# A change to a kernel

A Trainium2 kernel in raw Bass. Each change is traced through the code before it is run; then its result is given, and at the end why.

## The inputs

From the reference program:

~~~python
D_MODEL = 1024
BATCH = 1
SEQ = 256
DEPTH = 2
CTX_LEN = 256
GRID_W = 64
N_EVEN = (DEPTH + 1) // 2
N_ODD = DEPTH // 2
EPS = 1e-6
NEG_INF = -1e30
ATT_HEADS = 8
ATT_KV_HEADS = 2
ATT_GROUP = ATT_HEADS // ATT_KV_HEADS
ATT_HEAD_DIM = 64
WINDOW = 128
ATT_BLOCK = 128
ROPE_BASE = 10000.0
DN_HEADS = 8
DN_HEAD_DIM = 64
DN_WIDTH = DN_HEADS * DN_HEAD_DIM
DN_CONV = 5
DN_CHUNK = 64
HYB_SPLITS = (ATT_HEADS * ATT_HEAD_DIM, ATT_KV_HEADS * ATT_HEAD_DIM, ATT_KV_HEADS * ATT_HEAD_DIM,
              3 * DN_WIDTH, DN_WIDTH, 2 * DN_HEADS, 2 * DN_HEADS)
HYB_IN = sum(HYB_SPLITS)
HYB_MIX = ATT_HEADS * ATT_HEAD_DIM + DN_WIDTH
SSM_D_INNER = 2 * D_MODEL
SSM_HEAD_DIM = 64
SSM_HEADS = SSM_D_INNER // SSM_HEAD_DIM
SSM_GROUPS = 4
SSM_STATE = 128
SSM_CONV = 5
SSM_CHUNK = 128
SSM_CONV_DIM = SSM_D_INNER + 2 * SSM_GROUPS * SSM_STATE
SSM_SPLITS = (SSM_D_INNER, SSM_CONV_DIM, 2 * SSM_HEADS)
SSM_IN = sum(SSM_SPLITS)
FFN_DIM = 2816
FFN_CONV = 3
f32 = jnp.float32
~~~

The reference program's inputs, by name, type and shape:

~~~text
x: float32 [1, 256, 1024]
c: float32 [1, 1024]
ctx: float32 [1, 256, 1024]
c_ctx: float32 [1024]
mod_w: float32 [2, 1024, 6144]
mod_b: float32 [2, 6144]
norm_mix_g: float32 [2, 1024]
norm_ffn_g: float32 [2, 1024]
ffn_up: float32 [2, 1024, 5632]
ffn_conv: float32 [2, 3, 5632]
ffn_down: float32 [2, 2816, 1024]
hyb_w_in: float32 [1, 1024, 2848]
hyb_w_out: float32 [1, 1024, 1024]
att_sink: float32 [1, 8]
dn_conv: float32 [1, 5, 1536]
dn_a_log: float32 [1, 2, 8]
dn_dt_bias: float32 [1, 2, 8]
dn_norm_g: float32 [1, 64]
ssm_w_in: float32 [1, 1024, 5184]
ssm_conv: float32 [1, 5, 3072]
ssm_a_log: float32 [1, 2, 32]
ssm_dt_bias: float32 [1, 2, 32]
ssm_d: float32 [1, 32]
ssm_norm_g: float32 [1, 2048]
ssm_w_out: float32 [1, 2048, 1024]
final_g: float32 [1024]
~~~

## The kernel

This version passes the check below. Parts that the changes do not touch are left out, as marked.

~~~python
from contextlib import ExitStack
import numpy as np
import concourse.bass as bass
from concourse import mybir
ALU = mybir.AluOpType
ACT = mybir.ActivationFunctionType
AXX = mybir.AxisListType.X
F32 = mybir.dt.float32
F32R = mybir.dt.float32r
P = 128
D = 1024
KD = D // P
LC = 256
LL = 256
T = LC + LL
GRID_W = 64
EPS = 1e-6
NEG = -1e30
AH, AKV, HD = 8, 2, 64
# ... lines 20 to 22 left out
DNC = 64
# ... lines 24 to 29 left out
SH = SI // 64
# ... lines 31 to 46 left out
COL = {}
# ... lines 48 to 53 left out
def constants():
# ... lines 55 to 67 left out
    up = np.where(p[None, :] > p[:, None], NEG, 0.0)
# ... lines 69 to 85 left out
    step = np.ones((P, T))
    step[:, ::SC] = 0.0
    last, first = np.zeros((P, P)), np.zeros((P, P))
# ... lines 89 to 94 left out
class Tally:
    def __init__(self, sem):
        self.sem, self.base = sem, 0
    def at(self, n):
        return self.base + n
    def end(self, n):
        self.base += n
    def take(self, n):
        self.base += n
        return Mark(self.sem, self.base - n)
class Mark:
    def __init__(self, sem, base):
        self.sem, self.base = sem, base
    def at(self, n):
        return self.base + n
def take(tallies, counts):
    return tuple(t.take(n) for t, n in zip(tallies, counts))
class Chain:
    def __init__(self, sem):
        self.sem, self.n = sem, 0
    def link(self, eng, ins):
        self.n += 1
        ins.then_inc(self.sem, 1)
        eng.wait_ge(self.sem, self.n)
# ... lines 119 to 121 left out
        self.plan, self.need, self.total, self.issued = [], [], [0, 0], 0
        self.kinds = {"split": 0, "mod": 0, "extra": 0}
    def add(self, kind, parts):
        g = len(self.plan)
        self.plan.append((kind, self.kinds[kind], parts))
        self.kinds[kind] += 1
        self.total[g % 2] += 16 * len(parts)
        self.need.append(self.total[g % 2])
        return g
class Core:
    pass
def hyb_loads(k, w):
    r = w.rearrange("(k p) n -> p k n", p=P)
    s = k.stream
    first = None
    for a in range(2):
        parts = [((par * P, P), r[:, :, (4 * par + 2 * a) * HD:(4 * par + 2 * a) * HD + P]) for par in range(2)]
        g = s.add("split", parts)
        first = g if first is None else first
# ... lines 141 to 144 left out
            s.add("split", [((0, 2 * P), r[:, :, c0 + 2 * P * h:c0 + 2 * P * h + 2 * P])])
    return first
def col_loads(k, w, c0, c1, width=2 * P):
    r = w.rearrange("(k p) n -> p k n", p=P)
# ... lines 149 to 155 stand in the diff
        if c < len(first):
            slots.append(first[c])
# ... lines 158 to 168 stand in the diff
    slots = []
    for s in range(n_slots):
        ahead = [k.stream.add("extra", parts) for parts in extra] if s == n_slots - 1 else None
        slots.append(k.stream.add("split", [("rows", None, r[s])]))
    return slots, ahead
def att_row_loads(k, w, extra):
    slots = []
    for half in (1, 0):
        parts = []
        for par in range(2):
            rows = w[4 * par * HD:(4 * par + 4) * HD, half * 512:half * 512 + 512]
            parts.append(("rows4", par, rows.rearrange("(k p) n -> p k n", p=HD)))
# ... lines 181 to 183 left out
    ahead = [k.stream.add("extra", parts) for parts in extra]
# ... lines 185 to 192 left out
def issue_loads(k, sp, upto):
    s = k.stream
    upto = min(upto, len(s.plan))
    while s.issued < upto:
        g = s.issued
        kind, n, parts = s.plan[g]
        if g >= 2:
# ... lines 200 to 206 left out
            else:
                sp.wait_ge(k.mod_used.sem, m + 1)
        for part in parts:
            if part[0] in ("rows", "rows4"):
                dst = s.raw[:, g % 2, :].rearrange("p (k n) -> p k n", k=4 if part[0] == "rows4" else 2)
                if part[1] is not None:
                    dst = dst[part[1] * HD:part[1] * HD + HD]
                src = part[2]
            else:
                (c0, w), src = part
                dst = s.raw[:, g % 2, :].rearrange("p (k n) -> p k n", k=KD)[:, :, c0:c0 + w]
            sp.dma_start(dst, src).then_inc(s.landed[g % 2], 16)
        s.issued += 1
def await_load(k, eng, g):
    eng.wait_ge(k.stream.landed[g % 2], k.stream.need[g])
def split_hi(k, act, g, width=None):
# ... lines 223 to 227 left out
    act.activation(hi, raw, ACT.Copy).then_inc(k.hi_done.sem, 1)
# ... lines 229 to 237 left out
        ins = act.activation(split_heads(k.whi, n, h, j), raw_heads(k, g, h, j), ACT.Copy)
# ... lines 239 to 245 left out
        ins = dve.tensor_tensor(split_heads(k.wlo, n, h, j), raw_heads(k, g, h, j), split_heads(k.whi, n, h, j).bitcast(F32), ALU.subtract)
# ... lines 247 to 261 left out
    ins = act.activation(k.whi[:, n % 2, w], k.stream.raw[:, g % 2, w], ACT.Copy)
# ... lines 263 to 270 left out
    ins = dve.tensor_tensor(k.wlo[:, n % 2, w], k.stream.raw[:, g % 2, w], k.whi[:, n % 2, w].bitcast(F32), ALU.subtract)
# ... lines 272 to 279 left out
    ins = dve.tensor_tensor(k.wlo[:, n % 2, w], k.stream.raw[:, g % 2, w], k.whi[:, n % 2, w].bitcast(F32), ALU.subtract)
    if h == 1:
        ins.then_inc(k.lo_done.sem, 1)
def extra_hi(k, act, g):
    await_load(k, act, g)
    act.activation(k.xhi[:, k.stream.plan[g][1] % 2, :], k.stream.raw[:, g % 2, :], ACT.Copy).then_inc(k.x_hi_done.sem, 1)
def extra_lo(k, dve, g):
    await_load(k, dve, g)
    e = k.stream.plan[g][1]
    dve.wait_ge(k.x_hi_done.sem, k.x_hi_done.at(e + 1))
    dve.tensor_tensor(k.xlo[:, e % 2, :], k.stream.raw[:, g % 2, :], k.xhi[:, e % 2, :].bitcast(F32), ALU.subtract).then_inc(k.x_lo_done.sem, 1)
def view(k, slot, width):
    if width is None:
# ... lines 293 to 298 stand in the diff
    return k.mod_early_last[half][:, :, :] if g == 3 else k.mod_early[g][:, 4 * half:4 * half + 4, :]
def mod_products(k, pe, m):
    g, half = divmod(m, 2)
    n = mod_batch(g)
    i, last = MOD_BATCHES[n].index(g), len(MOD_BATCHES[n]) - 1
    if g < len(k.mod_early):
        pe.wait_ge(k.mod_in[g], 32)
        w = early_half(k, g, half)
    else:
        load = k.mod_load[m]
        await_load(k, pe, load)
        w = k.stream.raw[:, load % 2, :].rearrange("p (k n) -> p k n", k=4)
    if half == 0 and i == 0 and n > 0:
        pe.wait_ge(k.mod_out, n)
    c = 14 - 2 * i
    for j in range(4):
# ... lines 315 to 320 stand in the diff
def mod_turn(k, pe, n):
    pe.wait_ge(k.mod_rowed, n + 1)
    w = 2 * len(MOD_BATCHES[n])
    for j in range(4):
        mm = pe.matmul(k.pb[7][:, w * j:w * j + w], k.modrow[:, j * P:j * P + P], k.pick[:, 0:w], start=True, stop=True)
    mm.then_inc(k.mod_turned, 1)
def mod_bias(k, dve, n):
# ... lines 328 to 338 stand in the diff
        c = COL["norm_mix_g"] + 4 * r
        gb = k.par[:, c:c + 4].rearrange("p (m s) -> p m s", s=1).to_broadcast([P, 4, 2])
        k.vchain.link(dve, dve.scalar_tensor_tensor(out=k.gain[:, 0, 0, 4 * r:4 * r + 4, :], in0=k.mod[:, 0, 8 + 4 * r:12 + 4 * r, :],
                                                    scalar=1.0, in1=gb, op0=ALU.add, op1=ALU.mult))
        return
    for which, at in enumerate((2, 8)):
        if i <= at < i + ng:
# ... lines 346 to 348 left out
            k.vchain.link(dve, dve.scalar_tensor_tensor(out=k.gain[:, layer, which, :, :], in0=k.mod[:, layer, 4 * at:4 * at + KD, :],
                                                        scalar=1.0, in1=gb, op0=ALU.add, op1=ALU.mult))
def stage_start(k, a, hT, lT, first, xtok, rows, crow, sq, r, xnorm):
    nc = k.nc
    with ExitStack() as st:
# ... lines 354 to 381 left out
        def load_mod(eng, g):
            for half in range(2):
                r = a["mod_w"][0].rearrange("(h k p) n -> h p k n", k=4, p=P)[half]
                eng.dma_start(early_half(k, g, half), r[:, :, g * 512:g * 512 + 512]).then_inc(k.mod_in[g], 16)
# ... lines 386 to 395 left out
        def _(pool):
            pool.memset(k.condpad[:, :, :], 0.0).then_inc(k.s_set, 1)
            pool.memset(k.ones[:, :], 1.0).then_inc(k.s_set, 1)
# ... lines 399 to 404 left out
        def _(act):
# ... lines 406 to 409 left out
            for t, parts in enumerate(ROWS):
                at = 0
                for name, cnt in parts:
# ... lines 413 to 415 left out
                    elif name == "dn_norm_g":
                        for half in range(2):
                            act.dma_start(rows[at:at + 1, t, half * HD:half * HD + HD], a["dn_norm_g"]).then_inc(k.s_rows, 16)
# ... lines 419 to 433 left out
            act.activation(k.condpad[:, :, 14:16].rearrange("p k s -> p s k"),
                           k.pb[6][:, 0:16].rearrange("p (s k) -> p s k", s=2), ACT.Silu).then_inc(k.s_cond, 1)
# ... lines 436 to 443 left out
            act.activation(r[:, :], k.pb[6][:, 0:P], ACT.Sqrt, bias=k.eps[:, 0:1], scale=1.0 / D).then_inc(root_done.sem, 1)
            act.wait_ge(k.s_rows, 16 * k.n_rows)
            act.activation(k.dncol[32:48, 2:3], k.dncol[32:48, 0:1], ACT.Exp).then_inc(k.s_exp, 1)
            act.activation(k.smcol[0:2 * SH, 2:3], k.smcol[0:2 * SH, 0:1], ACT.Exp).then_inc(k.s_exp, 1)
            mod_row(k, act, 0)
            query_hi(k, act, first, 0, k.x_hi_done.sem)
            def high(c):
                act.wait_ge(hl_done.sem, hl_done.at(c + 1))
                act.wait_ge(h_done.sem, h_done.at(c + 1))
                act.activation(hT[:, c, :], h(c), ACT.Copy).then_inc(hi_done.sem, 1)
            act.wait_ge(hl_done.sem, hl_done.at(1))
            for c in range(KD):
# ... lines 456 to 462 left out
                act.activation(h(c)[:, 0:LC], xn(c)[:, 0:LC], ACT.Identity, bias=k.mod[:, 0, c, 0:1],
                               scale=k.gain[:, 0, 0, c, 0:1]).then_inc(h_done.sem, 1)
# ... lines 465 to 470 left out
        def _(pe):
# ... lines 472 to 490 left out
            pe.wait_ge(k.s_cond, 1)
# ... lines 492 to 502 left out
            pe.matmul(head_bank[:, 0:AH + SH], k.ones[0:1, :], k.sinkrow[0:1, :], start=True, stop=True).then_inc(k.s_turn.sem, 1)
# ... lines 504 to 530 left out
        def _(dve):
# ... lines 532 to 551 left out
            for c in range(KD):
                if c == 4:
                    low(3)
                    dve.wait_ge(k.hi_done.sem, k.stream.plan[first][1] + 1)
                    query_lo(k, dve, first, 1, k.lo_done.sem)
                    normed(4)
                    dve.wait_ge(k.s_exp, 2)
# ... lines 559 to 572 left out
            dve.wait_ge(k.hi_done.sem, k.stream.plan[first + 1][1] + 1)
# ... lines 574 to 585 left out
        mm = pe.matmul(out, wh, xh, start=(start and n == 0), stop=False)
# ... lines 587 to 589 left out
        mm = pe.matmul(out, wl, xh, start=False, stop=(stop and n == last))
    return mm
def conv_taps(k, dve, acc, bank, w, taps, n_seg):
    half = taps // 2
# ... lines 594 to 600 left out
        ins = dve.scalar_tensor_tensor(out=ao, in0=bo, scalar=w(j), in1=ao, op0=ALU.mult, op1=ALU.add)
# ... lines 602 to 608 left out
        mm = pe.matmul(out[par * HD:par * HD + HD, :], bc(one, [n, HD]), rows, start=True, stop=True)
# ... lines 610 to 612 left out
def stage_hyb_attention(k, a, d, g0, hT, lT, qkvT, zT, gt, attq, cath, catl):
# ... lines 614 to 616 left out
    with ExitStack() as st:
        def sb(name, shape, dt=F32):
            return st.enter_context(nc.sbuf_tensor(name, shape, dt))
# ... lines 620 to 632 left out
        step = rt[:, :, :].rearrange("p a n -> p (a n)")[0:16, :]
# ... lines 634 to 654 left out
        NP = 16
# ... lines 656 to 674 left out
        def _(pe):
            def gemm(i, half):
# ... lines 677 to 686 left out
                mm = split_matmuls(pe, k.pb[i % 2][0:w, :], [
                    (wh[:, kk, m * P:m * P + w], wl[:, kk, m * P:m * P + w], hT[:, kk, :], lT[:, kk, :]) for kk in range(4 * half, 4 * half + 4)],
                    start=(half == 0), stop=(half == 1), frees=k.w_used.sem if half == 0 and m == 0 and s > 0 else None)
# ... lines 690 to 806 left out
        def _(act):
# ... lines 808 to 811 left out
            def gates():
# ... lines 813 to 885 left out
        def _(dve):
# ... lines 887 to 916 left out
            def gates(i):
# ... lines 918 to 1018 left out
class RowGemm:
    def __init__(self, k, layer, gate, g, n_slots, pairs_of, t0, up=None, opens=False, ynorm=None, parts=1):
# ... lines 1021 to 1024 left out
        self.up, self.opens, self.ynorm = up, opens, ynorm
# ... lines 1026 to 1031 left out
    def pe(self, pe, after=None, first=0):
        k, n = self.k, self.n
        for s in range(first, self.n_slots):
# ... lines 1035 to 1037 left out
            if self.up is not None:
                pe.wait_ge(self.up.gl_done.sem, self.up.gl_done.at(2 * s + 2))
# ... lines 1040 to 1047 left out
            if s == 0 and self.ynorm is not None:
                early, late = (0, 1, 2, 4, 5, 6), (3, 7)
# ... lines 1050 to 1057 left out
            elif s < self.n_slots - 1:
                for q in range(2):
                    for m in (0, 1, 2, 3, 6, 7, 4, 5) if s == 0 and self.up is not None and self.up.paired else range(KD):
                        if s == 0 and q == 0 and m >= 4 and self.up is not None:
                            i = next(i for i in range(2 * KF - 4, 2 * KF) if self.up.bank_at(i) == ROW_BANKS[m])
                            pe.wait_ge(self.up.conv_done.sem, self.up.conv_done.at(i + 1))
                        if s == 0 and q == 0 and m == 3 and self.up is not None and self.up.mods is not None:
                            pe.wait_ge(k.mod_out, mod_batch(self.up.mods // 2) + 1)
# ... lines 1066 to 1103 left out
class OutProduct(RowGemm):
# ... lines 1105 to 1117 left out
    def pe_rest(self, pe, out, after):
        k = self.k
        ctx, lat = slice(0, LC), slice(LC, T)
# ... lines 1121 to 1141 left out
        self.delta(pe, 2, ctx, frees=k.w_used.sem)
# ... lines 1143 to 1145 left out
        self.pe(pe, after, first=3)
class Squares:
    def __init__(self, k, row, sq, acc, sq_done, acc_done):
        self.k, self.row, self.sq, self.acc, self.sq_done, self.acc_done = k, row, sq, acc, sq_done, acc_done
# ... lines 1150 to 1155 left out
    def dve_add(self, dve, j):
# ... lines 1157 to 1159 left out
        first = self.sq[:, 0, :] if j == 1 else self.acc[:, :]
        dve.tensor_tensor(self.acc[:, :], first, self.sq[:, j % 2, :], ALU.add).then_inc(self.acc_done.sem, 1)
# ... lines 1162 to 1166 left out
class Norm:
# ... lines 1168 to 1185 left out
    def act_root(self, act):
        k, rows = self.k, 32 * self.nt
        act.wait_ge(self.sum_done.sem, self.sum_done.at(1))
        act.activation(self.r[0:rows, :], self.sum_bank[0:rows, 0:P], ACT.Sqrt, bias=k.eps[0:rows, 0:1],
                       scale=1.0 / D).then_inc(self.root_done.sem, 1)
# ... lines 1191 to 1263 left out
class PartNorm:
# ... lines 1265 to 1276 left out
    def part(self, x, p, c):
# ... lines 1278 to 1280 left out
    def acc(self, p):
# ... lines 1282 to 1286 left out
    def act_carry(self, act, m):
        row = self.row
        act.wait_ge(row.out_done.sem, row.out_done.at(m + 1))
        act.activation(self.tmp(m), row.bank(m)[:, row.cols(1)], ACT.Copy,
                       scale=self.k.mod[:, row.layer, row.gate * KD + m, self.seg(1):self.seg(1) + 1]).then_inc(self.tmp_done.sem, 1)
# ... lines 1292 to 1304 left out
    def pool_add(self, pool, p, j):
# ... lines 1306 to 1308 left out
        first = self.sq(KD * p) if j == 1 else self.acc(p)
        pool.tensor_tensor(self.acc(p), first, self.sq(KD * p + j), ALU.add).then_inc(self.acc_done.sem, 1)
# ... lines 1311 to 1324 left out
    def act_root(self, act, p):
        k, rows = self.k, 32 * self.nt
        act.wait_ge(self.sum_done.sem, self.sum_done.at(p + 1))
        act.activation(self.b.pr[0:rows, p, :], k.pb[ROW_BANKS[0]][0:rows, 0:P], ACT.Sqrt, bias=k.eps[0:rows, 0:1],
                       scale=1.0 / D).then_inc(self.root_done.sem, 1)
# ... lines 1330 to 1352 left out
    def act_hi(self, act, n):
# ... lines 1354 to 1356 left out
        act.activation(self.part(self.hT, p, c), self.xn(n), ACT.Identity,
                       bias=k.mod[:, self.layer, 3 * self.which * KD + c, s:s + 1]).then_inc(self.hi_done.sem, 1)
    def dve_lo(self, dve, n):
# ... lines 1360 to 1362 left out
        dve.scalar_tensor_tensor(out=self.part(self.lT, p, c), in0=self.xn(n), scalar=k.mod[:, self.layer, 3 * self.which * KD + c, s:s + 1],
                                 in1=self.part(self.hT, p, c).bitcast(F32), op0=ALU.add, op1=ALU.subtract).then_inc(self.lo_done.sem, 1)
# ... lines 1365 to 1409 left out
    def pool(self, pool):
        for j in range(1, 6):
            self.pool_add(pool, 0, j)
        for m in range(KD):
            self.pool_carry(pool, m)
        for j in range(1, 6):
            self.pool_add(pool, 1, j)
# ... lines 1417 to 1432 left out
class FfnUp:
    def __init__(self, k, layer, slots, after, norm, gh, gl, acc, mods=None, paired=False):
        self.mods, self.paired = mods, paired
        self.slots = slots + [after]
        self.k, self.layer, self.norm, self.gh, self.gl, self.acc = k, layer, norm, gh, gl, acc
# ... lines 1438 to 1449 left out
        at = COL["ffn_conv"] + self.layer * 6 * KF + (i // 2) + (i % 2) * KF
        return lambda j: self.k.par[:, at + 2 * KF * j:at + 2 * KF * j + 1]
    def pe(self, pe):
# ... lines 1453 to 1457 left out
        for s in range(2 if self.paired else 1, KF):
            ns = k.stream.plan[self.slots[s]][1]
# ... lines 1460 to 1463 left out
            for m in range(2):
                i = 2 * s + m
                if self.before(i) >= 0:
                    pe.wait_ge(self.conv_done.sem, self.conv_done.at(self.before(i) + 1))
# ... lines 1468 to 1477 stand in the diff
            a = acc[:, (2 * s + 1) % 4, :]
            act.wait_ge(self.conv_done.sem, self.conv_done.at(2 * s + 2))
            act.activation(a, a, ACT.Silu).then_inc(self.silu_done.sem, 1)
        def hi(s):
            act.wait_ge(self.prod_done.sem, self.prod_done.at(s + 1))
            act.activation(self.gh(s), acc[:, (2 * s) % 4, :], ACT.Copy).then_inc(self.gh_done.sem, 1)
        for s in range(KF):
            for n in ((2, 3), (), ())[s] if self.paired and s < 3 else (s + 1,) if s > 0 else ():
# ... lines 1486 to 1491 stand in the diff
            for m in range(2):
# ... lines 1493 to 1503 stand in the diff
            a, b = acc[:, (2 * s) % 4, :], acc[:, (2 * s + 1) % 4, :]
            dve.wait_ge(self.silu_done.sem, self.silu_done.at(s + 1))
            dve.tensor_tensor(a, a, b, ALU.mult).then_inc(self.prod_done.sem, 1)
        def lo(s):
            dve.wait_ge(self.gh_done.sem, self.gh_done.at(s + 1))
            dve.tensor_tensor(self.gl(s), acc[:, (2 * s) % 4, :], self.gh(s).bitcast(F32), ALU.subtract).then_inc(self.gl_done.sem, 1)
        for s in range(KF):
# ... lines 1511 to 1516 left out
            for m in range(2):
                i = 2 * s + m
                dve.wait_ge(self.seed_done.sem, self.seed_done.at(i + 1))
                conv_taps(k, dve, acc[:, i % 4, :], self.bank(i), self.taps(i), 3, self.n // LC).then_inc(self.conv_done.sem, 1)
# ... lines 1521 to 1525 left out
class Final:
# ... lines 1527 to 1554 left out
    def act(self, act):
        k = self.k
        act.activation(k.scratch[0:1, 0:1], k.eps[0:1, 0:1], ACT.Sqrt)
        for m in range(KD):
            self.squares.act_square(act, m)
            g = k.par[:, COL["final_g"] + m:COL["final_g"] + m + 1]
            act.activation(self.xs[:, m, :], k.xT[:, m, LC:T], ACT.Copy, scale=g).then_inc(self.g_done.sem, 1)
# ... lines 1562 to 1567 left out
        for h in range(2):
            act.activation(self.xg[:, 1, h * 512:h * 512 + 512], self.turn_banks[1][h][:, :], ACT.Copy,
                           scale=self.ss[:, 1:2]).then_inc(self.y1_done.sem, 1)
# ... lines 1571 to 1601 left out
def delta_columns(k, st, gt):
    d = Deltas()
    def sb(name, shape):
        return st.enter_context(k.nc.sbuf_tensor(name, shape, F32, side="right"))
# ... lines 1606 to 1614 left out
def delta_buffers(k, d, st):
    nc = k.nc
    def sb(name, shape, dt=F32):
        return st.enter_context(nc.sbuf_tensor(name, shape, dt))
# ... lines 1619 to 1628 left out
def stage_delta_solve(k, d, qkvT, zT, of, ob, hi, lo, row, upto):
# ... lines 1630 to 1634 left out
    LV = 5
    NP = NCH // 2
# ... lines 1637 to 1641 left out
    mods = {it: [] for it in range(NP * LV)}
# ... lines 1643 to 1645 left out
    with ExitStack() as st:
        def sb(name, shape):
            return st.enter_context(nc.sbuf_tensor(name, shape, F32))
        dec = sb("decay", [P, 8, DNC])
        AT, Tm, Om, Xm = d.AT, d.Tm, d.Om, d.Xm
        S = sb("dn_state", [P, 2, 8, DNC])
# ... lines 1652 to 1667 left out
        def at(j):
            return AT[:, j % 4, :, :]
# ... lines 1670 to 1698 left out
        def _(pe):
# ... lines 1700 to 1846 left out
            for n, (name, s) in enumerate(tail):
# ... lines 1848 to 1852 left out
                for m, c in blocks[2 * n - 2:2 * n]:
                    if c == 0 and m < 7:
                        pe.wait_ge(fl_done.sem, fl_done.at(m - 3))
                    elif c == 0:
                        pe.wait_ge(k.lo_done.sem, k.stream.plan[row.g[0]][1] + 1)
                    row.att(pe, m, c)
        @block.scalar
        def _(act):
# ... lines 1861 to 1867 left out
            def keys(j):
                act.wait_ge(kv_done.sem, kv_done.at(j + 1))
                act.activation(d.kvtok[:, ORDER[j], 0, :, :], v8(kv_bank(j)[:, :])[:, 0:4, :], ACT.Copy).then_inc(kc_done.sem, 1)
            def turned(j):
                act.wait_ge(t2_done.sem, t2_done.at(j + 1))
                act.activation(Tm[:, j % 4, :, :], v8(spread_bank(j)[:, :]), ACT.Copy).then_inc(t2c_done.sem, 1)
# ... lines 1874 to 1886 left out
            for pi in range(NP):
                for lv in range(LV):
                    it = pi * LV + lv
                    for l in range(2):
                        e = event(pi, lv, l)
                        act.wait_ge(x_done.sem, x_done.at(e + 1))
                        act.activation(Xm[:, l, :, :], v8(XY(l)[:, :]), ACT.Copy).then_inc(xc_done.sem, 1)
# ... lines 1894 to 1913 left out
                    else:
                        if lv == 0:
                            act.activation(zT[:, :, :], zT[:, :, :], ACT.Silu).then_inc(zs_done.sem, 1)
# ... lines 1917 to 1929 left out
        def _(pool):
# ... lines 1931 to 1937 left out
            def queries(j):
                n = ORDER[j]
                gt = v24(d.grow[:, :, n * DNC:n * DNC + DNC])
# ... lines 1941 to 2110 left out
class DeltaOut:
# ... lines 2112 to 2114 left out
        self.of, self.ob, self.z, self.hi, self.lo = (x[:, :, w] for x in (of, ob, zT, hi, lo))
# ... lines 2116 to 2149 left out
    def dve_scale(self, dve, half):
        k = self.k
        ng = k.par[:, COL["dn_norm_g"]:COL["dn_norm_g"] + 1]
# ... lines 2153 to 2168 left out
class SsmIn:
# ... lines 2170 to 2182 left out
        self.gates = SsdGates(k, b, self)
# ... lines 2184 to 2273 left out
    def act(self, act):
        k, b, chunks, acc = self.k, self.b, self.chunks, self.b.acc
        def seed(i, j):
# ... lines 2277 to 2280 left out
            act.activation(acc[:, j % 4, 0:n], self.bank(i)[:, 0:n], ACT.Copy, scale=self.taps(j)(2)).then_inc(self.seed_done.sem, 1)
        def silu(i, j):
# ... lines 2283 to 2286 left out
            act.activation(self.feature(j), acc[:, j % 4, 0:n], ACT.Silu).then_inc(self.silu_done.sem, 1)
        def tok(j):
            act.wait_ge(self.tr_done.sem, self.tr_done.at(j + 1))
            dst = b.xtok[:, :, j * P:j * P + P] if j < 16 else b.btok[:, :, (j - 16) * P:(j - 16) * P + P]
            act.activation(dst, self.turn_bank(j)[:, :].rearrange("p (t n) -> p t n", t=4), ACT.Copy).then_inc(self.tk_done.sem, 1)
        def gated(c):
            act.wait_ge(self.mm_done.sem, self.mm_done.at(self.z0 + c + 1))
            act.activation(b.zT[:, c, :], self.bank(self.z0 + c)[:, 0:LL], ACT.Silu).then_inc(self.z_done.sem, 1)
        def masked(t):
            act.wait_ge(self.sc_done.sem, self.sc_done.at(t + 1))
            act.activation(b.scm[:, t, :, :], self.state_bank(t)[:, :].rearrange("p (g n) -> p g n", g=SG), ACT.Copy).then_inc(self.scm_done.sem, 1)
        def state(e):
            act.wait_ge(self.xu_done.sem, self.xu_done.at(self.products(e)))
            dr, g = divmod(e, 4)
            act.activation(self.state(dr, 0)[:, g * 512:g * 512 + 512], self.state_bank(e)[:, :], ACT.Copy).then_inc(self.s0_done.sem, 1)
        act.dma_start(b.kc[:, :], self.consts).then_inc(self.gates.s_k.sem, 16)
        for i, (s, m, kind, c) in enumerate(chunks):
# ... lines 2304 to 2326 left out
            if z == 3:
                act.wait_ge(self.blk_done.sem, self.blk_done.at(2))
                act.activation(b.gb[0:64, :, :, :], b.blk[0:64, :, :, :], ACT.Copy).then_inc(self.bh_done.sem, 1)
                act.activation(b.eb[64:P, :, :, :], b.blk[64:P, :, :, :], ACT.Copy).then_inc(self.bh_done.sem, 1)
# ... lines 2331 to 2333 left out
    def dve(self, dve):
        k, b, acc = self.k, self.b, self.b.acc
        def weigh(n):
# ... lines 2337 to 2352 left out
        for i, (s, m, kind, c) in enumerate(self.chunks):
# ... lines 2354 to 2359 left out
            if j is not None:
                n = LL if j >= 20 else T
                dve.wait_ge(self.seed_done.sem, self.seed_done.at(j + 1))
                conv_taps(k, dve, acc[:, j % 4, 0:n], self.bank(i)[:, 0:n], self.taps(j), 5, n // LC).then_inc(self.out_done.sem, 1)
# ... lines 2364 to 2397 left out
    def pool(self, pool):
        b = self.b
        for e in range(8):
            dr, g = divmod(e, 4)
            pool.wait_ge(self.s0_done.sem, self.s0_done.at(e + 1))
            if e >= 2:
                pool.wait_ge(self.s1_done.sem, self.s1_done.at(e - 1))
            ge = heads(b.gcols[:, 3, 2 + dr, dr * SH + 8 * g:dr * SH + 8 * g + 8], 8)
            pool.tensor_tensor(b.tmp[:, e % 2, :].rearrange("p (h n) -> p h n", h=8),
                               self.state(dr, 0)[:, g * 512:g * 512 + 512].rearrange("p (h n) -> p h n", h=8), ge,
                               ALU.mult).then_inc(self.tmp_done.sem, 1)
class SsdGates:
# ... lines 2410 to 2414 left out
        self.step = kc[:, 4 * P:4 * P + T]
# ... lines 2416 to 2421 left out
    def act_exp(self, act):
# ... lines 2423 to 2426 left out
        act.activation(dtf[:, 2, :], dtf[:, 2, :], ACT.Exp, scale=-1.0).then_inc(self.exp_done.sem, 1)
# ... lines 2428 to 2439 left out
    def dve_cumulate(self, dve):
        k, dtf, H2, step = self.k, self.dtf, self.H2, self.step
# ... lines 2442 to 2444 left out
        dve.tensor_tensor_scan(dtf[0:SH, 1, :], step[0:SH, :], dtf[0:SH, 2, :], 0.0, ALU.mult, ALU.add).then_inc(self.g_done.sem, 1)
        dve.tensor_tensor_scan(dtf[SH:H2, 1, ::-1], step[SH:H2, :], dtf[SH:H2, 2, ::-1], 0.0, ALU.mult, ALU.add).then_inc(self.g_done.sem, 1)
# ... lines 2447 to 2493 left out
    def act_constants(self, act):
        k, b, done = self.k, self.b, self.ssm.cr_done
        act.wait_ge(self.s_k.sem, self.s_k.at(16))
        act.activation(b.cr[:, 0:P], k.ident, ACT.Copy).then_inc(done.sem, 1)
        act.activation(b.cr[:, P:3 * P], self.neg, ACT.Copy).then_inc(done.sem, 1)
        act.activation(b.cr[:, 3 * P:3 * P + 16], self.quad, ACT.Copy).then_inc(done.sem, 1)
def heads(ap, n, w=64):
    return bc(ap.rearrange("p (h o) -> p h o", o=1), [P, n, w])
class SsdOut:
    units = [(q, t, dr) for q in range(8) for t in range(2) for dr in range(2)]
    def __init__(self, k, b, S, first, ynorm):
        self.k, self.b, self.S, self.first, self.ynorm = k, b, S, first, ynorm
# ... lines 2506 to 2522 left out
        D, E, Y, S, v4, over = self.D, self.E, self.Y, self.S, self.v4, self.over
# ... lines 2524 to 2576 left out
        D, E, Y, S, v4, over = self.D, self.E, self.Y, self.S, self.v4, self.over
# ... lines 2578 to 2611 left out
    def pool(self, pool):
        k, b, units, NU = self.k, self.b, self.units, len(self.units)
        D, E, Y, S, v4, over = self.D, self.E, self.Y, self.S, self.v4, self.over
        def skip(q):
            for t in range(2):
                if q >= 2:
                    pool.wait_ge(self.ap_done.sem, self.ap_done.at(4 * (q - 1)))
                pool.tensor_tensor(v4(b.xd[:, t, q % 2, :]), v4(b.xtok[:, 2 + t, q * 256:q * 256 + 256]),
                                   bc(k.bcast[:, AH + 4 * q:AH + 4 * q + 4].rearrange("p (h o) -> p h o", o=1), [P, 4, 64]),
                                   ALU.mult).then_inc(self.xd_done.sem, 1)
        skip(0)
        for u in range(0, NU, 2):
            q, t, dr = units[u]
            if t == 0 and q + 1 < 8:
                skip(q + 1)
    def dve(self, dve):
        k, b, units, NU = self.k, self.b, self.units, len(self.units)
        D, E, Y, S, v4, over = self.D, self.E, self.Y, self.S, self.v4, self.over
# ... lines 2630 to 2635 left out
        def weigh(u):
# ... lines 2637 to 2640 left out
            for h in range(4):
                step = b.gcols[:, 1, 2 + t, SH + 4 * q + h:SH + 4 * q + h + 1]
# ... lines 2643 to 2645 left out
        def leave(q):
            dve.wait_ge(self.ap_done.sem, self.ap_done.at(4 * q + 4))
            dve.tensor_tensor(b.y[:, 2 * q:2 * q + 2, :], k.pb[5 + q % 2][:, :].rearrange("p (c n) -> p c n", c=2),
                              b.zT[:, 2 * q:2 * q + 2, :], ALU.mult).then_inc(self.y_done.sem, 1)
# ... lines 2650 to 2660 left out
class YNorm:
# ... lines 2662 to 2674 left out
    def act_root(self, act, p):
        w = slice(p * P, p * P + P)
        act.activation(self.b.rr[:, w], self.k.pb[7][:, w], ACT.Sqrt, bias=self.k.eps[:, 0:1], scale=1.0 / 512).then_inc(self.root_done.sem, 1)
    def act_copy(self, act, p):
        act.wait_ge(self.spread_done.sem, self.spread_done.at(p + 1))
        act.activation(self.b.rs[:, p, :], self.spread_bank()[:, :], ACT.Copy).then_inc(self.copied.sem, 1)
    def act_hi(self, act, c):
        act.wait_ge(self.yn_done.sem, self.yn_done.at(c + 1))
        act.activation(self.yh[:, c // 2, c % 2, :], self.b.yn[:, c % 3, :], ACT.Copy).then_inc(self.hi_done.sem, 1)
# ... lines 2684 to 2699 left out
def stage_layer0_tail(k, a, row0, g_up, g_down, g_ssm, out, h, gh, gl, b):
    nc = k.nc
    with ExitStack() as st:
        norm1 = PartNorm(k, 0, 1, row0, h[0], h[1], b, g_up)
        up = FfnUp(k, 0, g_up, g_down[0], norm1, gh, gl, b.acc, mods=32, paired=True)
# ... lines 2705 to 2712 left out
        def _(pe):
            row0.pe_rest(pe, out, norm1.pe_after)
            up.pe(pe)
# ... lines 2716 to 2718 left out
        def _(act):
            out.act_square(act)
            row0.act_splits(act, 2, 3)
            out.act_root(act)
            extra_hi(k, act, g_up[0])
            out.act_high(act)
# ... lines 2725 to 2730 stand in the diff
            extra_hi(k, act, g_ssm[1])
            down.act_splits(act, KF // 2 - 1, KF // 2)
            norm2.act(act)
            ssm.act(act)
        @block.vector
        def _(dve):
# ... lines 2737 to 2748 left out
            up.dve(dve)
            down.dve_splits(dve, 1, KF // 2 - 1)
            extra_lo(k, dve, g_ssm[0])
            extra_lo(k, dve, g_ssm[1])
            down.dve_splits(dve, KF // 2 - 1, KF // 2)
            norm2.dve(dve)
            ssm.dve(dve)
# ... lines 2756 to 2761 stand in the diff
def stage_layer1_tail(k, S, g_sout, g_up, g_down, yh, yl, h, gh, gl, b, out):
    nc = k.nc
    with ExitStack() as st:
        ynorm = YNorm(k, b, yh, yl)
# ... lines 2766 to 2768 left out
        up = FfnUp(k, 1, g_up, g_down[0], norm, gh, gl, b.acc)
        down = RowGemm(k, 1, 5, g_down, KF // 2, lambda c: (gh(c), gl(c)), LC, up=up)
        fin = Final(k, down, b.sq, b.acc1, b.xs, b.xg, b.ss)
        block = st.enter_context(nc.Block())
        @block.sync
        def _(sp):
# ... lines 2775 to 2777 left out
            for (c0, w), part in k.ahead:
                sp.dma_start(k.ahead_raw[:, :].rearrange("p (k n) -> p k n", k=KD)[:, :, c0:c0 + w], part).then_inc(k.ahead_in, 16)
# ... lines 2780 to 2795 left out
        def _(act):
# ... lines 2797 to 2807 left out
            act.activation(k.ahead_hi[:, :], k.ahead_raw[:, :], ACT.Copy).then_inc(k.x_hi_done.sem, 1)
# ... lines 2809 to 2853 left out
def build_program(nc, a, out, until=None, dump=None):
    k = Core()
    k.nc = nc
    with ExitStack() as ctx:
        def sb(name, shape, dt=F32, stack=ctx):
            return stack.enter_context(nc.sbuf_tensor(name, shape, dt))
        def sem(name):
            return ctx.enter_context(nc.semaphore(name))
# ... lines 2862 to 2866 left out
        k.mod = sb("mod", [P, 2, 48, 2])
        k.gain = sb("mod_gain", [P, 2, 2, KD, 2])
        k.condpad = ctx.enter_context(nc.sbuf_tensor("cond_padded", [P, KD, 46], F32, side="right"))
        k.modrow = ctx.enter_context(nc.sbuf_tensor("mod_partial_sums", [P, 512], F32, side="right"))
        k.ones = sb("ones", [P, P])
# ... lines 2872 to 2879 left out
        k.pb = [ctx.enter_context(nc.psum_tensor(f"bank{i}", [P, 512], F32)) for i in range(8)]
        k.stream = Stream(raw, [sem(f"w_landed{i}") for i in range(2)])
        k.hi_done, k.lo_done, k.w_used, k.mod_used = (Tally(sem(n)) for n in ("w_hi", "w_lo", "w_used", "mod_used"))
        k.x_hi_done, k.x_lo_done = Tally(sem("w_hi_extra")), Tally(sem("w_lo_extra"))
        k.s_turn, k.s_copy = Tally(sem("setup_turned")), Tally(sem("setup_copied"))
        k.s_in, k.s_rows, k.s_set, k.s_exp, k.s_cond = (sem(n) for n in ("x_in", "rows_in", "set", "exp_cols", "cond_done"))
# ... lines 2886 to 2891 stand in the diff
                if x not in mixer:
                    mixer[x] = Tally(sem(f"mixer_{x}"))
            k.tallies[n] = tuple(mixer[x] if n in MIXER_STAGES else Tally(sem(f"{n}_{x}")) for x in names.split())
        k.n_rows = sum(2 if n == "dn_norm_g" else 1 for r in ROWS for n, _ in r) + 6
        k.mod_rowed, k.mod_turned, k.mod_out = (sem(n) for n in ("mod_rowed", "mod_turned", "mod_out"))
        k.mod_load = [None] * 2 * len(k.mod_in)
        k.stream.kinds["mod"] = len(k.mod_load)
# ... lines 2899 to 2907 stand in the diff
        g_ssm += col_loads(k, a["ssm_w_in"][0], S_X + 4 * P, S_DT)
        g_ssm += col_loads(k, a["ssm_w_in"][0], 0, S_X)
        up1 = a["ffn_up"][1].rearrange("(k p) n -> p k n", p=P)
        g_sout, _ = row_loads(k, a["ssm_w_out"][0], SI // P // 2)
        k.ahead = up_parts(up1, 0)
        g_up1 = pair_loads(k, a["ffn_up"][1], first=(None,))
# ... lines 2914 to 2922 left out
            dump(k, bufs)
            return True
        base = nc.sbuf_base
        def put(name, kb, shape, dt=F32):
            return nc.alloc_sbuf_tensor_at(name, shape, dt, offset=base + int(kb * 1024))
        cath, catl = put("cat_att_hi", 0, [P, 4, T], F32R), put("cat_att_lo", 8, [P, 4, T], F32R)
        ctx.enter_context(nc.sbuf_tensor("cat_att_place", [P, 4096], F32))
        zT = ctx.enter_context(nc.sbuf_tensor("dn_z", [P, 4, T], F32, side="right"))
        gt = ctx.enter_context(nc.sbuf_tensor("dn_gate_rows", [48, 4, T], F32, side="right"))
        d = delta_columns(k, ctx, gt)
        d.kc = put("dn_consts", 64, [P, d.n_kc])
        with ExitStack() as l0:
            qkvT = sb("dn_qkv", [P, 12, T], stack=l0)
            with ExitStack() as st:
                attq = sb("att_qkv", [P, 6, T], stack=st)
                hT, lT = acts(st, "h0", KD, T)
                ring(st, "hyb")
                k.mod_early = [put(f"mod_early{g}", 16 * g, [P, KD, 512]) for g in range(3)] + [None]
                k.mod_early_last = [put(f"mod_early3_{h}", 92 + 16 * h, [P, KD // 2, 512]) for h in range(2)]
                with ExitStack() as start:
                    stage_start(k, a, hT, lT, g_hyb, sb("xtok", [P, T // P, D], stack=start), sb("rows", [P, len(ROWS), P], stack=start),
                                sb("cond_rows", [16, P], stack=start), sb("sq", [P, 2, T], stack=start),
                                sb("rstd", [P, P], stack=start),
                                put("x_normed", 52, [P, KD, T]))
# ... lines 2947 to 2951 left out
            with ExitStack() as ds:
# ... lines 2953 to 2959 left out
                stage_delta_solve(k, d, qkvT, zT, of, ob, dnh, dnl, row0, g_out[2] + 1)
                if stop("dscan", of=of, ob=ob):
                    return
        out0 = DeltaOut(k, d, of, ob, zT, dnh, dnl, 1, put("do_sq", 64, [P, 4, LC])[:, :, :], put("do_rs", 68, [16, LC])[:, :],
                        put("do_y", 70, [P, 4, LC])[:, :, :], (k.pb[6], k.pb[6]))
        b = Core()
        k.xhi, k.xlo = put("w_hi_extra", 96, [P, 2, KD * 2 * P], F32R), put("w_lo_extra", 126, [P, 2, KD * 2 * P], F32R)
        b.ptmp = put("part_carry", 144, [P, KD, LC])
        b.psq, b.pacc, b.pxn, b.pr = put("part_sq", 112, [P, 6, LC]), put("part_acc", 118, [P, 2, LC]), put("part_xn", 120, [P, 4, LC]), put("part_r", 124, [P, 2, P])
        h0 = put("h", 64, [P, 2, 2, KD, LC], F32R)
        g1h, g1l = put("ffn0_g_hi_a", 96, [P, 14, T], F32R), put("ffn0_g_lo_a", 124, [P, 14, T], F32R)
# ... lines 2971 to 2977 stand in the diff
        b.dtf, b.gcols = put("ssm_dt", 132, [2 * SH, 3, T]), put("ssm_cols", 138, [P, 5, 4, 2 * SH])
        b.kc, b.lp = put("ssm_consts", 143, [P, 4 * P + T + 20]), put("log1p", 147.25, [2 * SH, T])
        b.S0, b.S1, b.xw, b.tmp = put("ssm_state_ctx", 64, [P, 2, SI]), put("ssm_state_lat", 0, [P, 2, SI]), put("x_weighted", 152, [P, 4, 512]), put("state_decayed", 160, [P, 2, 512])
        b.scm, b.blk, b.gb, b.eb = put("ssm_scores", 147.25, [P, 2, SG, P]), put("g_blocks", 164, [P, 2, 4, P]), put("g_spread", 112, [P, 2, 4, P], F32R), put("exp_g_spread", 116, [P, 2, 4, P], F32R)
        b.cr = put("ssm_consts_r", 168, [P, 3 * P + 16], F32R)
        ssm = stage_layer0_tail(k, a, row0, g_up0, g_down0, g_ssm, out0,
# ... lines 2984 to 2999 left out
        b.acc, b.sq, b.acc1, b.r = put("acc1", 152, [P, 4, LL]), put("norm1_sq", 160, [P, 2, LL]), put("norm1_acc", 162, [P, LL]), put("norm1_r", 168, [P, P])
# ... lines 3001 to 3023 left out
~~~

## The check

Each version is built for the chip and then run in the instruction-level simulator with its race detector on. The run must end, and the outputs must be finite and agree with the reference within bounds. A version can fail by a data race, a semaphore race, a deadlock, NaN or inf, wrong values, a read of memory that it has not written, or a refusal by the build. The simulator fills memory that was never written with NaN and refuses most reads of bytes that still belong to an earlier tile.

## Change 1, to the kernel above

~~~diff
--- before.py
+++ after.py
@@ -149,7 +149,7 @@
     return [k.stream.add("split", [((0, width), r[:, :, c:c + width])]) for c in range(c0, c1, width)]
 def up_parts(r, c):
     return [((0, P), r[:, :, c * P:c * P + P]), ((P, P), r[:, :, F + c * P:F + c * P + P])]
-def pair_loads(k, w, mod=None, g0=0, first=()):
+def pair_loads(k, w, first=()):
     r = w.rearrange("(k p) n -> p k n", p=P)
     slots = []
     for c in range(KF):
@@ -158,11 +158,6 @@
             continue
         slots.append(len(k.stream.plan))
         k.stream.add("split", up_parts(r, c))
-        if mod is not None and 2 <= c < 18:
-            g, h = divmod(c - 2, 2)
-            half = mod.rearrange("(h k p) n -> h p k n", k=4, p=P)[h]
-            k.mod_load.append(len(k.stream.plan))
-            k.stream.add("mod", [("rows4", None, half[:, :, (g0 + g) * 512:(g0 + g) * 512 + 512])])
     return slots
 def row_loads(k, w, n_slots, extra=()):
     r = w.rearrange("(s k p) n -> s p k n", k=2, p=P)
@@ -293,6 +288,7 @@
         return slot
     return slot.rearrange("p (k n) -> p k n", k=KD)[:, :, 0:width]
 MOD_BATCHES = ((0, 2), (1, 3), tuple(range(4, 12)), tuple(range(12, 16)), tuple(range(16, 24)))
+MOD_COLUMNS = 16
 def mod_batch(g):
     return next(n for n, groups in enumerate(MOD_BATCHES) if g in groups)
 def early_half(k, g, half):
@@ -315,6 +311,52 @@
         mm = pe.matmul(k.pb[7][32 * j:32 * j + 32, :], k.condpad[:, 4 * half + j, c:c + 32], w[:, j, :],
                        start=(half == 0 and i == 0), stop=(half == 1 and i == last))
     mm.then_inc(k.mod_used.sem, 1)
+def late_at(n):
+    return 2 + n // 3, n % 3
+def load_late(k, eng, m):
+    g, half = divmod(m, 2)
+    if m - 2 * MOD_COLUMNS >= 2:
+        eng.wait_ge(k.mod_used.sem, m - 1)
+    c = (g - 12) * 512
+    eng.dma_start(k.mod_late[:, m % 2, :, :], k.mod_late_w[half][:, :, c:c + 512]).then_inc(k.mod_in[m % 2], 16)
+def mod_weigh(k, act, n):
+    i, step = divmod(n, 4)
+    m, part = 2 * MOD_COLUMNS + n // 2, n % 2
+    if part == 0:
+        act.wait_ge(k.mod_in[m % 2], 32 + 16 * (n // 4 + 1))
+    if step == 0 and i >= 2:
+        act.wait_ge(k.mod_turned, mod_batch(m // 2) + i - 1)
+    if step > 0 and 3 * i + step - 1 >= 2:
+        u = 3 * i + step - 3
+        act.wait_ge(k.mod_added.sem, k.mod_added.at(u + u // 3 + 1))
+    for j in range(2):
+        dst = k.modacc[:, i % 2, j, :] if step == 0 else k.modtmp[:, (3 * i + step - 1) % 2, j, :]
+        ins = act.activation(dst, k.mod_late[:, m % 2, 2 * part + j, :], ACT.Copy, scale=k.condpad[:, 2 * step + j, 15:16])
+    if part == 1:
+        ins.then_inc(k.mod_used.sem, 1)
+        if n < 28:
+            load_late(k, act, m + 2)
+    else:
+        ins.then_inc(k.mod_half.sem, 1)
+def mod_add(k, pool, i):
+    acc = k.modacc[:, i % 2, :, :]
+    for step in range(1, 4):
+        half, part = divmod(step, 2)
+        if part == 1:
+            pool.wait_ge(k.mod_used.sem, 2 * (MOD_COLUMNS + i) + half + 1)
+        else:
+            pool.wait_ge(k.mod_half.sem, k.mod_half.at(2 * i + half + 1))
+        if step > 1:
+            pool.wait_ge(k.mod_added.sem, k.mod_added.at(4 * i + step - 1))
+        pool.tensor_tensor(acc, acc, k.modtmp[:, (3 * i + step - 1) % 2, :, :], ALU.add).then_inc(k.mod_added.sem, 1)
+    pool.wait_ge(k.mod_added.sem, k.mod_added.at(4 * i + 3))
+    pool.tensor_tensor(acc[:, 0, :], acc[:, 0, :], acc[:, 1, :], ALU.add).then_inc(k.mod_added.sem, 1)
+def mod_columns(k, pe, i):
+    pe.wait_ge(k.mod_added.sem, k.mod_added.at(4 * i + 4))
+    for j in range(4):
+        c = 8 * i + 2 * j
+        mm = pe.matmul(k.pb[7][:, c:c + 2], k.modacc[:, i % 2, 0, j * P:j * P + P], k.ones[:, 0:2], start=True, stop=True)
+    mm.then_inc(k.mod_turned, 1)
 def mod_row(k, act, n):
     act.wait_ge(k.mod_used.sem, 2 * sum(len(b) for b in MOD_BATCHES[:n + 1]))
     act.activation(k.modrow[:, :], k.pb[7][:, :], ACT.Copy).then_inc(k.mod_rowed, 1)
@@ -328,11 +370,12 @@
     groups = MOD_BATCHES[n]
     layer, i = divmod(groups[0], 12)
     ng, step = len(groups), groups[1] - groups[0]
-    dve.wait_ge(k.mod_turned, n + 1)
+    in_columns = groups[0] >= MOD_COLUMNS
+    dve.wait_ge(k.mod_turned, n + (ng if in_columns else 1))
     at, r = COL[f"mod_b{layer}"] + 4 * (i - i % step), i % step
     bias = k.par[:, at:at + 4 * ng * step].rearrange("p (g r j s) -> p r g j s", r=step, j=4, s=1)[:, r, :, :, :].to_broadcast([P, ng, 4, 2])
     mod = k.mod[:, layer, 4 * (i - r):4 * (i - r) + 4 * ng * step, :].rearrange("p (g r j) s -> p r g j s", r=step, j=4)[:, r, :, :, :]
-    turned = k.pb[7][:, 0:8 * ng].rearrange("p (j g s) -> p g j s", j=4, s=2)
+    turned = k.pb[7][:, 0:8 * ng].rearrange("p (g j s) -> p g j s" if in_columns else "p (j g s) -> p g j s", j=4, s=2)
     dve.tensor_tensor(mod, turned, bias, ALU.add).then_inc(k.mod_out, 1)
     if step == 2:
         dve.wait_ge(k.mod_out, n + 1)
@@ -1468,10 +1511,9 @@
                 split_matmuls(pe, by_seg(self.bank(i)), [
                     (wh[:, kk, m * P:m * P + P], wl[:, kk, m * P:m * P + P], hT[:, :, kk, :], lT[:, :, kk, :]) for kk in range(KD)],
                     frees=k.w_used.sem if m == 0 and s != (2 if self.paired else 1) else None).then_inc(self.mm_done.sem, 1)
-                if m == 0 and self.mods is not None and 2 <= s < 18:
-                    mod_products(k, pe, self.mods + s - 2)
-            if self.mods is not None and s == 20:
-                mod_turn(k, pe, mod_batch(self.mods // 2))
+            for i in range(8):
+                if self.mods is not None and late_at(4 * i + 3)[0] + 1 == s:
+                    mod_columns(k, pe, i)
     def act(self, act):
         k, acc = self.k, self.acc
         def gate(s):
@@ -1486,6 +1528,9 @@
                 split_hi(k, act, self.slots[n])
             if s >= 1:
                 gate(s - 1)
+            late = {late_at(n)[1]: n for n in range(32) if self.mods is not None and late_at(n)[0] == s}
+            if 0 in late:
+                mod_weigh(k, act, late[0])
             if s >= 2:
                 hi(s - 2)
                 act.wait_ge(self.gl_done.sem, self.gl_done.at(s - 1))
@@ -1493,11 +1538,14 @@
                 i = 2 * s + m
                 act.wait_ge(self.mm_done.sem, self.mm_done.at(i + 1))
                 act.activation(acc[:, i % 4, :], self.bank(i), ACT.Copy, scale=self.taps(i)(1)).then_inc(self.seed_done.sem, 1)
-            if self.mods is not None and s == 18:
-                mod_row(k, act, mod_batch(self.mods // 2))
+                if m + 1 in late:
+                    mod_weigh(k, act, late[m + 1])
         gate(KF - 1)
         hi(KF - 2)
         hi(KF - 1)
+    def pool(self, pool):
+        for i in range(8):
+            mod_add(self.k, pool, i)
     def dve(self, dve):
         k, acc = self.k, self.acc
         def prod(s):
@@ -2725,6 +2773,8 @@
             extra_hi(k, act, g_up[1])
             row0.act_splits(act, 3, 4)
             norm1.act(act)
+            for m in range(up.mods, up.mods + 2):
+                load_late(k, act, m)
             up.act(act)
             down.act_splits(act, 1, KF // 2 - 1)
             extra_hi(k, act, g_ssm[0])
@@ -2756,6 +2806,7 @@
         @block.gpsimd
         def _(pool):
             norm1.pool(pool)
+            up.pool(pool)
             norm2.pool(pool)
             ssm.pool(pool)
     return ssm
@@ -2886,6 +2937,9 @@
         k.ahead_in = sem("w_ahead_in")
         k.s_early, k.s_hl, k.mod_in = sem("early_in"), Tally(sem("h_latent")), [sem(f"mod_in{g}") for g in range(4)]
         k.vchain = Chain(sem("vector_chain"))
+        k.mod_half, k.mod_added = Tally(k.s_cond), Tally(k.s_exp)
+        k.mod_half.end(1)
+        k.mod_added.end(2)
         k.tallies, mixer = {}, {}
         for n, names in TALLIES.items():
             for x in names.split() if n in MIXER_STAGES else ():
@@ -2899,9 +2953,10 @@
         g_hyb = hyb_loads(k, a["hyb_w_in"][0])
         mod_loads(k, a["mod_w"][0], 4, 12)
         mod_loads(k, a["mod_w"][1], 0, 4)
+        k.mod_late_w = a["mod_w"][1].rearrange("(h k p) n -> h p k n", k=4, p=P)
         up0, ssm_in = (a[n][0].rearrange("(k p) n -> p k n", p=P) for n in ("ffn_up", "ssm_w_in"))
         g_out, ahead = att_row_loads(k, a["hyb_w_out"][0], [up_parts(up0, c) for c in range(2)])
-        g_up0 = pair_loads(k, a["ffn_up"][0], a["mod_w"][1], 4, first=ahead)
+        g_up0 = pair_loads(k, a["ffn_up"][0], first=ahead)
         g_down0, g_ssm = row_loads(k, a["ffn_down"][0], KF // 2, [[((0, 2 * P), ssm_in[:, :, c:c + 2 * P])] for c in (S_X, S_X + 2 * P)])
         g_ssm.append(len(k.stream.plan))
         k.stream.add("split", [((0, 2 * SH), a["ssm_w_in"][0].rearrange("(k p) n -> p k n", p=P)[:, :, S_DT:SSM_IN])])
@@ -2971,7 +3026,7 @@
         g2h, g2l = put("ffn0_g_hi_b", 0, [P, 8, T], F32R), put("ffn0_g_lo_b", 16, [P, 8, T], F32R)
         b.acc, b.sq, b.acc1, b.r = put("acc", 152, [P, 4, T]), put("norm_sq", 160, [P, 2, T]), put("norm_acc", 164, [P, T]), put("norm_r", 166, [P, P])
         b.xn = put("norm_xn", 160, [P, 3, T])
-        k.modrow = put("mod_row", 160, [P, 512])
+        k.mod_late, k.modacc, k.modtmp = put("mod_late", 0, [P, 2, 4, 512]), put("mod_sums", 16, [P, 2, 2, 512]), put("mod_products", 24, [P, 2, 2, 512])
         b.xf = put("ssm_x", 160, [P, 4, T])
         b.xtok, b.zT = put("ssm_x_tok", 0, [P, 4, SI]), put("ssm_z", 96, [P, 16, LL])
         b.BT, b.btok, b.CT = put("ssm_BT", 112, [P, SG, T]), put("ssm_b_tok", 120, [P, 4, SG * SN]), put("ssm_CT", 128, [P, SG, LL])
~~~

### Trace

1. Hunks in order.
   - `pair_loads`: loses its 16 interleaved "mod" loads, so later plan indices and parities shift.
   - New helpers: `MOD_COLUMNS`, `late_at`, `load_late`, `mod_weigh`, `mod_add`, `mod_columns`. They touch `mod_late`, `modacc`, `modtmp`, bank 7, and `mod_in[0..1]`, `mod_used`, `mod_half`, `mod_added`, `mod_turned`.
   - `mod_bias`: new wait count and column order for batch 4.
   - `FfnUp.pe`/`act`/`pool`: products, turn and row are replaced.
   - Tail stage: two first loads on the scalar queue, and `up.pool`.
   - Setup: `mod_half` on `s_cond` with base 1, `mod_added` on `s_exp` with base 2, `mod_late_w`.
   - Placement: `mod_late` 0-16 KiB, `modacc` 16-24, `modtmp` 24-32; `mod_row` at 160 goes.

2. Stream. `need` is computed from the plan, and consumers index `raw` by `g % 2` from the same plan, so shifted parity stays consistent. `mod_load` starts with 8 entries; `mod_loads` adds groups 4..11 (16) and 12..15 (8), giving 32, which matches products 0..31. `issue_loads` waits on the consumer of the load two back. Nothing refers to the removed entries.

3. DMA counts. `mod_in[0]` and `[1]` stand at 32 from the two early halves. For n=0, m=32, wait 48; n=2, m=33, `mod_in[1]` at 48; n=4, m=34, wait 64; n=30, m=47, wait 32+16*8=160. Each semaphore gets eight loads, 32+128=160. Loads 32 and 33 are issued before `up.act`; n=1,3,...,27 issue 34..47. Can two loads share a semaphore in flight? Load m waits `mod_used >= m - 1`, meaning load m-2 was weighed, hence landed. Load 34 waits 33, raised by the n=1 activation, so overwriting a slot being read is also excluded. ScalarE is a strict FIFO by the Trainium skill's page on PSUM, which covers the part-0 reads before it.

4. Mixed producers on `mod_used`. TensorE raises it to 32 and ScalarE from 33. `mod_row` of batch 3 on ScalarE waits for 2*16=32, so the two sets do not mix. `s_cond` has one printed increment and `s_exp` two, with bases 1 and 2. Their early waiters (TensorE for 1, VectorE for 2) precede this stage's chain.

5. Arithmetic. step = n%4 = 2*half+part, so `mod_late[:, m % 2, 2*part+j]` is chunk 4*half+2*part+j = 2*step+j, the `condpad` chunk used. Column 15 is s=1. Is s=0 needed? Context uses `mod[:, 0, c, 0:1]`, so 1 is latent. Groups 16..23 are layer 1 from its gate on, and the layer-1 tail works from `LC` on latent tokens. Multiplying by `ones[:, 0:2]` puts the latent value in both columns. `pb[7][:, 8i+2j]` reaches column 63, and "p (g j s)" with eight groups reads exactly 64. All operands are fp32; `ones` is memset whole.

6. `modtmp` reuse. Product index v=3i+step-1 uses slot v%2 and needs v-2 added. For i=0, step=3: u=0, wait 1. For i=1, step=1: v=3, u=1, wait 2. For i=1, step=3: v=5, u=3, wait 5, the first add of i=1. For i=7, step=3: u=21, wait 29 = 4*7+1. The count with the fourth add per group is right.

7. Pool. For i=0 it waits `mod_used` 33 (steps 0 and 1 finished by FIFO), then `mod_half.at(2)`, then `mod_used` 34; i=7 gives 47, `at(16)`, 48. The accumulate chain waits 4i+1, 4i+2, 4i+3 before each dependent add, which the Trainium skill's GPSIMD page asks for across cores. GpSimd touches only SBUF here. TensorE waits 4i+4.

8. `modacc` reuse. i=2 waits `mod_turned >= 5`: batches 0..3 gave 4 and column group 0 gives the fifth. i=7 waits 10, group 5. Group 7 makes 12, and `mod_bias` waits 4+8=12.

9. Could the engines lock? TensorE runs groups 0..7 at the ends of s=4,5,6,8,9,10,12,13. Their last weighings are in scalar steps 3,4,5,7,8,9,11,12, always the step before.
   - n=8 (i=2) sits in scalar step 4 after seed m=1, hence after both matmul groups of s=4. TensorE is then at group 0, needing only n=3.
   - n=12, step 6 first place, needs group 1, end of s=5.
   - n=20, step 8 last place, needs group 3, end of s=8, fed by n=15 in step 7.
   - n=28, step 11, needs group 5, end of s=10.
   No cycle. `late` keys 0,1,2 are all served; the last step has 30 and 31. The `paired` loop starts at s=2, before the first column group.

10. Bank 7. `mod_products` carried `pe.wait_ge(k.mod_out, n)`, now gone for batch 4. Is the batch-3 bias read still before group 0? Group 0 waits on the pool, fed by ScalarE steps that already waited for VectorE's `conv_done`. If that bias read precedes this up-projection in VectorE's stream, it is covered; its call site is left out. The up banks avoided 7 already, since the old partial sums lived there from s=2 to 17. The next printed use, the down gemm at m==3, waits `mod_out` 5. The bias read starts only after all eight groups, so no reader meets a write.

11. Memory 0-32 KiB. Before: `cath`/`catl` and older mixer buffers. TensorE reads them for row 0, and the norm that ScalarE finishes before `load_late` needs every row-0 output. After: `ffn0_g_hi_b` at 0-16 and `ffn0_g_lo_b` at 16-32, 8 slots beside 14 in the first part. Does an up slot land there too early? The mapping is left out; with slots 14..21 there, the first write is `hi(14)` in scalar step 16. It follows matmuls of s=14, issued after group 7 at s=13, which follows all pool adds and weighings. VectorE's `gl(14)` follows `gh_done`. Closed for that mapping. `modrow` has no remaining caller for batch 4, and `condpad` was already live through s=17.

12. Weighing. Counts, slots and schedule all agree. The riskiest access is the overlay of `mod_sums`/`mod_products` on `ffn0_g_lo_b`, closed by `pe.wait_ge(k.mod_added.sem, k.mod_added.at(4 * i + 4))` for i=7 before the s=14 matmuls. The left-out `gh`/`gl` mapping and earlier tenants of 16-32 KiB are the residue. A pass is forecast.

Verdict before the run: it passes the check (chance of passing: 80 in 100).

### Result

The version passed the check. It also gave the right result on a Trainium2 chip.

## Why change 1 passed

A near version failed with a data race:

~~~text
RaceCondition: Single-core race (core 0)
WRITE(part_carry_6484) without proper synchronization with prior op WRITE(dn_gate_rows) that updates mod_in0 to 48, but this WRITE only waited on mod_in0 >= 32. The prior op is SDMA packets on HWDGE queue of Activation (qActDynamicHW) engines 0,1,2,3,4,5,6,7,8,9,10,11,12,13,14,15 (#22 on engine 0).
Prior Instruction I-10357 : ACT DMACopy out=[dt.float32@dn_gate_rows_set:[[2048, 128], [512, 4], [1, 512]]] in=[dt.float32@in_mod_w_set+6293504:[[6144, 128], [786432, 4], [1, 512]]] queue=qActDynamicHW mode=Copy oob_is_err=True cce_op=AluOpType.bypass single_packet=False ant_dge_precooked=True  update:S[mod_in0]+=16
[cut]
~~~

From that version to this one (the hunks that bear on the fault; 4 others are left out):

~~~diff
--- before.py
+++ after.py
@@ -312,36 +312,37 @@
                        start=(half == 0 and i == 0), stop=(half == 1 and i == last))
     mm.then_inc(k.mod_used.sem, 1)
+def late_at(n):
+    return 2 + n // 3, n % 3
 def load_late(k, eng, m):
     g, half = divmod(m, 2)
-    if g > MOD_COLUMNS or half > 0:
-        eng.wait_ge(k.mod_used.sem, m)
+    if m - 2 * MOD_COLUMNS >= 2:
+        eng.wait_ge(k.mod_used.sem, m - 1)
     c = (g - 12) * 512
-    eng.dma_start(k.mod_late[:, :, :], k.mod_late_w[half][:, :, c:c + 512]).then_inc(k.mod_in[0], 16)
-def await_late(k, eng, m):
-    eng.wait_ge(k.mod_in[0], 32 + 16 * (m - 2 * MOD_COLUMNS + 1))
-def mod_weigh(k, act, m, part):
-    g, half = divmod(m, 2)
-    i, step = g - MOD_COLUMNS, 2 * half + part
+    eng.dma_start(k.mod_late[:, m % 2, :, :], k.mod_late_w[half][:, :, c:c + 512]).then_inc(k.mod_in[m % 2], 16)
+def mod_weigh(k, act, n):
+    i, step = divmod(n, 4)
+    m, part = 2 * MOD_COLUMNS + n // 2, n % 2
     if part == 0:
-        await_late(k, act, m)
+        act.wait_ge(k.mod_in[m % 2], 32 + 16 * (n // 4 + 1))
     if step == 0 and i >= 2:
-        act.wait_ge(k.mod_turned, mod_batch(g) + i - 1)
+        act.wait_ge(k.mod_turned, mod_batch(m // 2) + i - 1)
     if step > 0 and 3 * i + step - 1 >= 2:
-        n = 3 * i + step - 3
-        act.wait_ge(k.mod_added.sem, k.mod_added.at(n + n // 3 + 1))
+        u = 3 * i + step - 3
+        act.wait_ge(k.mod_added.sem, k.mod_added.at(u + u // 3 + 1))
     for j in range(2):
         dst = k.modacc[:, i % 2, j, :] if step == 0 else k.modtmp[:, (3 * i + step - 1) % 2, j, :]
-        ins = act.activation(dst, k.mod_late[:, 2 * part + j, :], ACT.Copy, scale=k.condpad[:, 4 * half + 2 * part + j, 15:16])
+        ins = act.activation(dst, k.mod_late[:, m % 2, 2 * part + j, :], ACT.Copy, scale=k.condpad[:, 2 * step + j, 15:16])
     if part == 1:
         ins.then_inc(k.mod_used.sem, 1)
+        if n < 28:
+            load_late(k, act, m + 2)
     else:
         ins.then_inc(k.mod_half.sem, 1)
-def mod_add(k, pool, g):
-    i = g - MOD_COLUMNS
+def mod_add(k, pool, i):
     acc = k.modacc[:, i % 2, :, :]
     for step in range(1, 4):
         half, part = divmod(step, 2)
         if part == 1:
-            pool.wait_ge(k.mod_used.sem, 2 * g + half + 1)
+            pool.wait_ge(k.mod_used.sem, 2 * (MOD_COLUMNS + i) + half + 1)
         else:
             pool.wait_ge(k.mod_half.sem, k.mod_half.at(2 * i + half + 1))
@@ -2774,6 +2773,7 @@
             extra_hi(k, act, g_up[1])
             row0.act_splits(act, 3, 4)
-            load_late(k, act, up.mods)
             norm1.act(act)
+            for m in range(up.mods, up.mods + 2):
+                load_late(k, act, m)
             up.act(act)
             down.act_splits(act, 1, KF // 2 - 1)
@@ -2984,8 +2984,5 @@
         ctx.enter_context(nc.sbuf_tensor("cat_att_place", [P, 4096], F32))
         zT = ctx.enter_context(nc.sbuf_tensor("dn_z", [P, 4, T], F32, side="right"))
-        k.modacc = zT[:, :, :].rearrange("p (g j) n -> p g j n", j=2)
-        gates = ctx.enter_context(nc.sbuf_tensor("dn_gate_rows", [P, 4, T], F32, side="right"))
-        gt = gates[0:48]
-        k.mod_late = gates
+        gt = ctx.enter_context(nc.sbuf_tensor("dn_gate_rows", [48, 4, T], F32, side="right"))
         d = delta_columns(k, ctx, gt)
         d.kc = put("dn_consts", 64, [P, d.n_kc])
@@ -3030,5 +3027,5 @@
         b.acc, b.sq, b.acc1, b.r = put("acc", 152, [P, 4, T]), put("norm_sq", 160, [P, 2, T]), put("norm_acc", 164, [P, T]), put("norm_r", 166, [P, P])
         b.xn = put("norm_xn", 160, [P, 3, T])
-        k.modtmp = put("mod_products", 160, [P, 2, 2, 512])
+        k.mod_late, k.modacc, k.modtmp = put("mod_late", 0, [P, 2, 4, 512]), put("mod_sums", 16, [P, 2, 2, 512]), put("mod_products", 24, [P, 2, 2, 512])
         b.xf = put("ssm_x", 160, [P, 4, T])
         b.xtok, b.zT = put("ssm_x_tok", 0, [P, 4, SI]), put("ssm_z", 96, [P, 16, LL])
~~~

The easiest break is the first late load. It is a DMA issued by ScalarE, whose destination must hold nothing live until `mod_weigh` waits for it.

The near version called `load_late(k, act, up.mods)` ahead of `norm1.act(act)` and wrote `gates`, the full-height `dn_gate_rows`. I-10357 is that load: source offset 6293504 is 1024 * 6144 + 2048, so layer 1, half 0, column (16 - 12) * 512, m=32. It raises `mod_in0` to 48. A write to `part_carry` had seen only 32, so the two tensors shared bytes while the norm ran. The message does not print the second instruction; likely it is `act_carry` of `norm1`.

Here both halves of the hazard are gone. `for m in range(up.mods, up.mods + 2): load_late(k, act, m)` follows `norm1.act(act)`, and `put("mod_late", 0, [P, 2, 4, 512])` fills 0 to 16 KiB, while `part_carry` holds 144 to 152. The earlier readers of 0 to 16, the row-0 products from `cath`/`catl`, are behind `act.wait_ge(row.out_done.sem, row.out_done.at(m + 1))` in the norm. The rule comes from the message and a skill page: a DMA's bytes are settled only at its full semaphore count.

The trace in hindsight. The forecast was right. Step 11 decided it: it ties the place of `load_late` after the norm to the row-0 outputs. The near version issued its load before the norm, into bytes that `part_carry` shares; the trace does not compare the new range with `part_carry`. Step 3 closes slot reuse, and its counts (48, 64, 160) recompute. So do those of steps 6 to 9, such as 29, 10, 12 and the column steps 4, 5, 6, 8, 9, 10, 12, 13. Step 12 ranks the overlay on `ffn0_g_lo_b` as riskiest, where the near run points at the first load's destination. Step 10 rested on the left-out call site of the batch 3 bias, step 11 on the left-out `gh`/`gl` mapping. The pass settles both for the checker, and the run on the chip gave right values.

To carry over. When a prefetch DMA is given a home in reused on-chip memory, compare its byte range with every buffer written or read between its issue and the first wait on its full count, including buffers under other names. Check its issue point against the last reader of the old bytes.
